# A change to a kernel

A Trainium2 kernel in raw Bass. Each change is traced through the code before it is run; then its result is given, and at the end why.

## The inputs

From the reference program:

~~~python
D_MODEL = 1024
BATCH = 1
SEQ = 256
DEPTH = 2
N_MIXERS = 2
N_CONV = (DEPTH + 1) // 2
N_ATTN = DEPTH // 2
CONV_WIDTH = 31
N_HEADS = 8
HEAD_DIM = D_MODEL // (2 * N_HEADS)
V_DIM = 2 * HEAD_DIM
Q_BLOCK = 128
NUM_BUCKETS = 32
MAX_EXACT = NUM_BUCKETS // 2
MAX_DISTANCE = 128
D_FF = int(math.ceil(8 * D_MODEL / 3 / 256) * 256)
PLE_DIM = 256
EPS = 1e-6
DEPTH_2 = 1
CHUNK = 64
SGU_BLOCK = 128
D_A = 1024
A_GROUPS = 8
A_GROUP_DIM = D_A // A_GROUPS
D_B = 1024
POOL_WINDOWS = (2, 4, 8, 16)
B_GROUPS = len(POOL_WINDOWS)
B_GROUP_DIM = D_B // B_GROUPS
D_C = 1024
CONV_WIDTH_2 = 3
N_BRANCH = 3
SPLIT_SIZES = (D_A, D_A, D_A, D_B, D_B, D_C, D_C, D_C, D_C, N_BRANCH * D_MODEL)
N_IN = sum(SPLIT_SIZES)
SPLIT_OFFSETS = tuple(int(o) for o in np.cumsum(SPLIT_SIZES)[:-1])
RMS_EPS = 1e-6
LN_EPS = 1e-5
_drawn_inputs = setup_inputs
def setup_inputs(seed=0):
    out = dict(first_inputs(seed))
    for name, value in second_inputs(seed + 1).items():
        if name != "x":
            out[name + "_2"] = value
    return out
def setup_inputs(seed=0):
    import zlib
    import numpy as np
    out = dict(_drawn_inputs(seed))
    spreads = {}
    factors = {'conv_b_pw1': 3.064,
     'conv_ln_b': 3.394,
     'attn_q_norm_g': 2.681,
     'attn_k_norm_g': 2.743,
     'attn_lambda_k2': 4.135,
     'ple_norm_g': 5.14,
     'sgu_ln_g_2': 8.0,
     'sgu_ln_b_2': 48.807,
     'sgu_b_2': 8.0,
     'pool_b_2': 8.0,
     'pool_scale_2': 3.62,
     'conv_b_2': 50.073,
     'attn_lambda_k1': 2.856}
    for name, (base, spread) in spreads.items():
        noise = np.random.default_rng([zlib.crc32(name.encode()), seed]).standard_normal(out[name].shape)
        drawn = base * np.exp(spread * noise) if base else spread * noise
        out[name] = __import__('jax').numpy.asarray(drawn.astype(out[name].dtype))
    for name, factor in factors.items():
        out[name] = (out[name] * factor).astype(out[name].dtype)
    return out
~~~

## The kernel

This version passes the check below. Parts that the changes do not touch are left out, as marked.

~~~python
import math
from contextlib import ExitStack
import numpy as np
import concourse.bass as bass
from concourse import mybir
F32 = mybir.dt.float32
F32R = mybir.dt.float32r
I32 = mybir.dt.int32
ALU = mybir.AluOpType
ACT = mybir.ActivationFunctionType
AX = mybir.AxisListType.X
P = 128
SEQ, D = 256, 1024
TT = SEQ // P
KB = D // P
DFF = 2816
# ... lines 17 to 26 left out
HALF = 2048
RAW, SPLIT = 4, 3
GU = DFF // 256
DIRECT = (1, 4)
# ... lines 31 to 100 stand in the diff
                  ("ffn_g1", 8), ("ple_g0", 8), ("ple_g1", 8), ("attn_g", 8), ("norm_g2", 8), ("c3_w", 24),
                  ("c3_b", 8), ("q_g", 1), ("k_g", 1), ("sub_g", 1), ("sgu_b", 8), ("dw_w", 8 * TAPS), ("dw_q", 4 * 32)]:
    PCOL[_name] = PCOLS
    PCOLS += _n
CONV_PE = 4
PW_ORDER = (0, 4, 1, 5, 2, 6, 7, 3)
POOL_LO = (*range(2, 11), G["ple0"] + 1, G["ple1"] + 1)
PW_AT = {f: q for q, f in enumerate(PW_ORDER)}
PADDED = 288
LANE, QUADS, ROUNDS = 32, 4, 8
SPREAD = 4 * (ROUNDS - 1) + SEQ
HELD_PIECE = 13
def build(nc, ws, x_tok, p_feat, par, rows, lam_rows, rel, onehot, sgu_w, pool_m, toep, u_scr, out):
    ctx = ExitStack()
    with ctx:
# ... lines 116 to 119 left out
        raw = sb("raw", [P, RAW, HALF])
# ... lines 121 to 123 left out
        x_hi = sb("x_hi", [P, KB, SEQ], F32R)
        x_lo = sb("x_lo", [P, KB, SEQ], F32R)
        z_hi = sb("z_hi", [P, KB, SEQ], F32R)
        z_lo = sb("z_lo", [P, KB, SEQ], F32R)
        q_hi = sb("q_hi", [P, 4, 4, P], F32R)
        q_lo = sb("q_lo", [P, 4, 4, P], F32R)
        prm = sb("prm", [P, PCOLS])
        ident = sb("ident", [P, P])
        ones = sb("ones", [P, P])
        st = sb("st", [P, 96])
        st2 = sb("st2", [P, 64])
# ... lines 135 to 140 left out
        arena = sb("arena", [P, NA])
        banks = [ctx.enter_context(nc.psum_tensor(f"bank{b}", [P, 512], F32)) for b in range(8)]
        def view(off, *dims):
            n = int(np.prod(dims))
            assert off + n <= NA
            v = arena[:, off:off + n]
            if len(dims) == 1:
                return v
            names = "abcd"[:len(dims)]
            return v.rearrange(f"p ({' '.join(names)}) -> p {' '.join(names)}",
                               **{c: d for c, d in zip(names, dims)})
# ... lines 152 to 169 left out
        one_32nd = st[:, 86:87]
        y_diag = wide[:, 2, :].rearrange("p (t c) -> p t c", t=TT)
        pp = view(15616, TT, D)
# ... lines 173 to 179 stand in the diff
        x_f32 = view(9216, KB, SEQ)
        gate_t = view(2048, 2, 512)
        prod_t = view(3072, 2, 512)
# ... lines 183 to 196 left out
        av = view(2048, TT, D)
        au = view(4096, TT, D)
        az = view(6144, TT, D)
# ... lines 200 to 221 left out
        raw_loaded = [sem(f"raw_loaded{s}") for s in range(RAW)]
        hi_done, lo_done, w_used = sem("hi_done"), sem("lo_done"), sem("w_used")
# ... lines 224 to 227 left out
        def S(name):
            if name not in ev:
                ev[name] = sem(name)
            return ev[name]
        def lo_ready(eng, g):
            if g == 0:
                eng.wait_ge(S("first_lo_b"), 1)
            elif g in POOL_LO:
                eng.wait_ge(S("lo_pool"), POOL_LO.index(g) + 1)
            else:
                eng.wait_ge(lo_done, g - len([p for p in POOL_LO if p < g]))
# ... lines 239 to 244 left out
        def operand(o):
            if o in SUM_OF_OP:
                return sums[:, SUM_SLOT[SUM_OF_OP[o][2]], :]
            return raw[:, PIECE_OF[o] % RAW, :]
        def loaded(eng, p):
# ... lines 250 to 258 stand in the diff
        jobs = {}
        job_no = {}
        block = ctx.enter_context(nc.Block())
        @block.sync
        def _(sp):
            for t in range(TT):
                sp.dma_start(h[:, t, :], x_tok[t * P:(t + 1) * P, :]).then_inc(S(f"ld_h{t}"), 16)
            sp.dma_start(prm[:, :], par).then_inc(S("ld_par"), 16)
            sp.dma_start(raw[:, 0, 0:D], ws[0][:, 0:D]).then_inc(S("raw_first"), 16)
            sp.dma_start(raw[:, 0, D:HALF], ws[0][:, D:HALF]).then_inc(raw_loaded[0], 16)
            for g in range(1, NPIECE):
                if g == RAW:
                    sp.dma_start(p_t0, p_feat[0]).then_inc(S("ld_p0"), 16)
# ... lines 272 to 281 stand in the diff
            for n_ in range(2):
                sp.wait_ge(S("out_ready_0"), n_ + 1)
                sp.dma_start(out[0:P, n_ * 512:(n_ + 1) * 512], av[:, 0, n_ * 512:(n_ + 1) * 512]).then_inc(S("stored"), 16)
            sp.wait_ge(S("out_left"), 1)
            sp.dma_start(out[P:2 * P, 0:512], av[:, 1, 0:512]).then_inc(S("stored"), 16)
            sp.wait_ge(S("stored"), 64)
# ... lines 288 to 291 left out
        def _(pe):
# ... lines 293 to 298 left out
            def end(key, b, ins, piece=None, release=None):
# ... lines 300 to 316 left out
            def passes(g, dst, a_hi, a_lo, t, ks, cols, first, last, wait_low):
# ... lines 318 to 328 left out
            def token_chunk(key, g0, a_hi, a_lo, ready=None, between=None, release=None, hooks={}, at=0):
                for a in range(2):
                    pe.wait_ge(hi_done, g0 + a + 1)
                    for t in range(TT):
                        b = at + t
                        if ready:
                            ready(a, t)
                        if a == 0:
                            begin(b)
                        ins = passes(g0 + a, banks[b][:, :], a_hi, a_lo, t, [4 * a + k for k in range(4)],
                                     [slice(k * 512, (k + 1) * 512) for k in range(4)], a == 0, a == 1, t == 0)
                        if a == 1:
                            end((key, t), b, ins, g0 + 1 if t == 1 else None, release(t) if release else None)
                        elif t == 1:
                            ins.then_inc(w_used, 1)
                        for step in hooks.get((a, t), ()):
                            step()
                    if a == 0 and between:
                        between()
# ... lines 348 to 368 left out
            def ready_from(m):
                def ready(a, t):
                    wait_job((m, a, t))
                return ready
# ... lines 373 to 410 left out
            def later(m, n):
                if m in DIRECT or m in BY_TILE:
                    return {(0, t): [lambda t=t: h_job(m, n, t)] for t in range(TT)}
                return {(0, 0): [lambda: h_jobs(m, n)]}
            def product(key, o, a_hi, a_lo, b, start, release):
                pe.wait_ge(hi_done, o + 1)
                begin(b)
                for j, (a_part, w_part) in enumerate(((a_hi, w_hi), (a_lo, w_hi), (a_hi, w_lo))):
                    if j == 2:
                        lo_ready(pe, o)
                    for k in range(4):
                        ins = pe.matmul(banks[b][:, :], a_part[:, k, :], w_part[:, o % SPLIT, k * 512:(k + 1) * 512],
                                        start=start and j == 0 and k == 0, stop=j == 2 and k == 3,
                                        skip_group_check=not start)
                end(key, b, ins, o, release)
            def ffn(layer, m):
                g0 = G[f"ffn{layer}"]
                t_bank = 3
                def hidden_job(i):
                    begin(t_bank)
                    for t in range(TT):
# ... lines 432 to 443 stand in the diff
                        for t in range(TT):
                            b = 4 + 2 * n + t
                            if first:
                                begin(b)
                            ins = passes(g, banks[b][:, :], z_hi, z_lo, t, [(2 * i + k) % KB for k in range(2)],
                                         [slice(k * D + n * 512, k * D + (n + 1) * 512) for k in range(2)],
                                         first, last, n == 0 and t == 0)
                            if last:
                                end(("ffn", layer, n, t), b, ins, g if n == 1 and t == 1 else None,
                                    (S("h_done"), 4 * (m + 1) + 2 * n + t + 1))
                            elif n == 1 and t == 1:
# ... lines 455 to 493 stand in the diff
                token_chunk(("ple", layer, 1), g0 + 2, x_hi, x_lo, between=lambda: h_jobs(m + 1, 0))
            def keep_warm(times, b):
                begin(b)
                for _ in range(times):
                    pe.transpose(banks[b][:, 0:P], ident[:, :], ident[:, :])
# ... lines 499 to 547 left out
            def pw1(f):
# ... lines 549 to 632 left out
            token_chunk(("pw2", 1), G["pw2"] + 2, z_hi, z_lo, between=lambda: h_jobs(0, 0), release=h_release(0, 1),
                        at=6)
# ... lines 635 to 662 left out
            def values(pair):
                def go():
# ... lines 665 to 667 left out
                    for i in range(2):
# ... lines 669 to 671 left out
                        t0, t1 = banks[b][:, i * P:(i + 1) * P], banks[b][:, (2 + i) * P:(3 + i) * P]
# ... lines 673 to 734 left out
            def job_ready(name):
                def ready(a, t):
# ... lines 737 to 740 left out
            for n in range(2):
                token_chunk(("wa", n), G["wa"] + 2 * n, z_hi, z_lo, ready=job_ready("ya") if n == 0 else None,
                            hooks={(0, 0): [y_jobs("ya", au, 1)]} if n == 0 else {})
# ... lines 744 to 779 left out
            for n in range(2):
                token_chunk(("wb", n), G["wb"] + 2 * n, z_hi, z_lo, ready=job_ready("yb") if n == 0 else None,
                            hooks={(0, 0): [y_jobs("yb", au, 1)]} if n == 0 else {})
# ... lines 783 to 792 left out
            for n in range(2):
                token_chunk(("wout", n), G["wout"] + 2 * n, x_hi, x_lo, ready=job_ready("merged") if n == 0 else None,
                            hooks={(0, 0): [y_jobs("merged", merged, 1)]} if n == 0 else {},
                            release=h_release(6, n))
        def take(eng, key):
            s, v, b, _ = filled[key]
            eng.wait_ge(s, v)
            return banks[b], bank_free[b]
# ... lines 801 to 803 left out
        def _(pool):
# ... lines 805 to 826 left out
            def build_taps(i):
                at = PCOL["dw_q"] + ROUNDS * QUADS * i
# ... lines 829 to 860 left out
            pool.tensor_tensor(y_part, y_part, y[:, 2, :], ALU.add).then_inc(S("y_part"), 1)
# ... lines 862 to 864 left out
            def biased(n_):
                for t in range(TT):
                    c = slice(n_ * 512, (n_ + 1) * 512)
                    pool.tensor_tensor(h[:, t, c], h[:, t, c], row_b2[:, c], ALU.add).then_inc(S("h_biased"), 1)
# ... lines 869 to 876 left out
            pool.tensor_tensor(st[:, 84:86], st[:, 82:84], st2[:, 56:58], ALU.pow).then_inc(S("y_r"), 1)
# ... lines 878 to 885 left out
            def h_factor(m):
# ... lines 887 to 890 left out
                pool.tensor_tensor(st2[:, 2 * m:2 * m + 2], st2[:, 58:60], st2[:, 56:58], ALU.pow).then_inc(S("r_done"), 1)
            def input_sums(m):
# ... lines 893 to 900 left out
                link(pool.tensor_tensor(q_f32[:, 2, :, :], q_f32[:, 1, :, :], a12, ALU.add))
                pool.tensor_tensor(q_f32[:, 3, :, :], a11, a21, ALU.subtract).then_inc(S("q_sums"), 1)
                pool.wait_ge(S("q_hi"), layer + 1)
                pool.wait_ge(S("q_sums"), layer + 1)
# ... lines 905 to 943 stand in the diff
            low(G["ple0"] + 1)
            h_factor(1)
            h_factor(2)
            for n_ in range(4):
                pool.wait_ge(S("qk_ss"), 2 * n_ + 2)
                c = slice(16 + 16 * (n_ % 2), 32 + 16 * (n_ % 2))
                link(pool.tensor_scalar(qk_v, st[:, c], 1.0 / HD, EPS, ALU.mult, ALU.add))
                pool.tensor_tensor(st2[:, c], qk_v, st2[:, 56:57].to_broadcast([P, 16]), ALU.pow).then_inc(S("qk_r"), 1)
            for n_ in range(2):
# ... lines 953 to 955 left out
                pool.tensor_tensor(st2[:, c], st2[:, c], st2[:, 56:57].to_broadcast([P, 8]), ALU.pow).then_inc(S("o_r"), 1)
# ... lines 957 to 967 left out
            pool.wait_ge(S("r_done"), 6)
# ... lines 969 to 980 left out
            for t in range(TT):
                pool.wait_ge(S("h_ss"), 27 + t)
                link(pool.tensor_tensor(st[:, 8 + t:9 + t], st2[:, 58 + t:59 + t], st[:, 2 + t:3 + t], ALU.add))
                pool.tensor_tensor(st2[:, 12 + t:13 + t], st[:, 8 + t:9 + t], st2[:, 56:57], ALU.pow).then_inc(S("out_r"), 1)
        @block.scalar
        def _(act):
# ... lines 987 to 995 left out
            def ahead(g):
                feed(g + SPLIT - 1)
# ... lines 998 to 1008 left out
            def scaled_hi(m, n, t, gname):
                bank, _ = take(act, ("tr", m, n, t))
# ... lines 1011 to 1024 left out
            def plain_hi(key, dst, k0, w):
                bank, _ = take(act, ("tr",) + key)
                src = bank[:, :].rearrange("p (k c) -> p k c", k=4)
                act.activation(dst[:, k0:k0 + 4, w], src, ACT.Copy).then_inc(S("t_hi"), 1)
            def ffn(layer, m, gname):
                g0 = G[f"ffn{layer}"]
                def hidden_hi(i):
                    bank, _ = take(act, ("tr", "hid", layer, i))
                    k0 = (2 * i) % KB
                    act.activation(z_hi[:, k0:k0 + 2, :], bank[:, :].rearrange("p (k s) -> p k s", k=2),
                                   ACT.Copy).then_inc(S("t_hi"), 1)
                def gated(i, t, src):
                    n = MADE_NO[layer, i, t]
                    if n > 2:
# ... lines 1039 to 1050 stand in the diff
                    for t in range(TT):
                        bank, _ = take(act, (("gu", layer, i), t))
                        gated(i, t, bank[:, 0:256])
                        if i == 0 and t == 0:
                            ahead(g + 1)
                    if i == 0:
# ... lines 1057 to 1102 stand in the diff
                h_stats(m + 1, 0)
                scaled_hi(m + 1, 1, 0, gname)
                h_stats(m + 1, 1)
# ... lines 1106 to 1108 left out
            def ple(layer, m):
                g0 = G[f"ple{layer}"]
                for n in range(2):
# ... lines 1112 to 1116 left out
                    for t in range(TT):
                        bank, free = take(act, (("ple", layer, n), t))
                        if n == 0 and t == 0:
                            act.wait_ge(S("r_done"), m + 1)
                        if n:
                            act.wait_ge(S("gate_used"), 4 * layer + t + 1)
                        act.activation(gate_t[:, t, :], bank[:, :], ACT.Sigmoid,
                                       scale=st2[:, 2 * m + t:2 * m + t + 1]).then_inc(free, 1)
# ... lines 1125 to 1146 left out
            act.activation(w_hi[:, 0, 0:D], raw[:, 0, 0:D], ACT.Copy).then_inc(S("first_hi"), 1)
# ... lines 1148 to 1150 left out
            act.activation(w_hi[:, 0, D:HALF], raw[:, 0, D:HALF], ACT.Copy).then_inc(hi_done, 1)
            fed[0] = 1
            feed(1)
            def sigmoid(f):
                q = PW_AT[f]
                bank, _ = take(act, ("pw1", f))
# ... lines 1157 to 1160 left out
            def conv_out(f):
                bank, _ = take(act, ("conv", f))
# ... lines 1163 to 1178 left out
            bank, _ = take(act, "bias")
# ... lines 1180 to 1287 left out
            def o_hi(n):
                for t in range(TT):
                    bank, _ = take(act, ("tr", "o", n, t))
# ... lines 1291 to 1380 left out
            for n in range(2):
                if n:
                    for w in range(4):
                        bank, _ = take(act, ("pool", w))
# ... lines 1385 to 1450 left out
        def _(dve):
# ... lines 1452 to 1466 left out
            def ahead(g):
                feed(g + SPLIT - 1)
            def rsqrt(src, v, yy, tmp, scale, eps, done, fill={}):
# ... lines 1470 to 1478 left out
                at = [0] * len(src)
                for j, step in enumerate(steps):
                    for i in range(len(src)):
                        if j:
                            dve.wait_ge(dve_step, at[i])
# ... lines 1484 to 1537 left out
            def ffn(layer, m, gname):
                g0 = G[f"ffn{layer}"]
                def hidden_lo(i):
                    bank, free = take(dve, ("tr", "hid", layer, i))
                    k0 = (2 * i) % KB
                    hi_count[0] += 1
                    dve.wait_ge(S("t_hi"), hi_count[0])
                    dve.tensor_tensor(z_lo[:, k0:k0 + 2, :], bank[:, :].rearrange("p (k s) -> p k s", k=2),
                                      z_hi[:, k0:k0 + 2, :].bitcast(F32), ALU.subtract).then_inc(free, 1)
# ... lines 1547 to 1589 stand in the diff
                    u_3, _ = take(dve, ("p7", n))
# ... lines 1591 to 1610 stand in the diff
                add_h(("ffn", layer, 1, 0), 1, 0)
                scaled_lo(m + 1, 0, 1, gname)
                add_h(("ffn", layer, 1, 1), 1, 1)
# ... lines 1614 to 1616 left out
            def add_h(key, n, t):
                bank, free = take(dve, key)
                hs = h[:, t, n * 512:(n + 1) * 512]
                dve.tensor_tensor(hs, hs, bank[:, :], ALU.add).then_inc(S("h_done"), 1)
            def ple(layer, m, gname):
                g0 = G[f"ple{layer}"]
                for n in range(2):
# ... lines 1624 to 1627 left out
                    for t in range(TT):
# ... lines 1629 to 1632 left out
                        dve.tensor_tensor(h[:, t, c], h[:, t, c], prod_t[:, t, :], ALU.add).then_inc(S("h_done"), 1)
# ... lines 1634 to 1640 left out
            dve.tensor_reduce(lanes, ident[:, :].rearrange("p (s c) -> p c s", s=QUADS), AX, ALU.add).then_inc(S("lanes"), 1)
            dve.wait_ge(S("x_r"), 1)
            dve.tensor_scalar(x_s[:, 0, :], h[:, 0, :], st2[:, 48:49], None, ALU.mult).then_inc(S("x_scaled_0"), 1)
            dve.wait_ge(S("x_r"), 2)
            for n_ in range(2):
                c = slice(n_ * 512, (n_ + 1) * 512)
                dve.tensor_scalar(x_s[:, 1, c], h[:, 1, c], st2[:, 49:50], None, ALU.mult).then_inc(S("x_scaled_1"), 1)
# ... lines 1648 to 1661 left out
            def gated(f):
                q = PW_AT[f]
                bank, free = take(dve, ("pw1", f))
                dve.wait_ge(S("sig"), q + 1)
                if f == CONV_PE + 3:
                    dve.wait_ge(S("u_out"), 16)
                dve.scalar_tensor_tensor(out=u_pad[:, slot[f], TAPS - 1:TAPS - 1 + SEQ], in0=bank[:, 0:SEQ], scalar=col("b_a", f),
                                         in1=sig[:, q % 2, :], op0=ALU.add, op1=ALU.mult).then_inc(S("u"), 1)
            def taps_on_vector(f, side):
                last = [0, 0]
# ... lines 1672 to 1674 left out
                sums = (banks[6][:, 0:SEQ], banks[6][:, SEQ:2 * SEQ])
# ... lines 1676 to 1772 left out
            def masked(hd):
# ... lines 1774 to 1776 left out
                for c in range(2):
                    bank, _ = take(dve, ("lg", hd, c))
# ... lines 1779 to 1974 left out
            for j in range(KB):
# ... lines 1976 to 1990 left out
                bank, _ = take(dve, ("cc", j, 1))
# ... lines 1992 to 2017 left out
            dve.tensor_scalar(av[:, 1, 0:512], av[:, 1, 0:512], st2[:, 13:14], None, ALU.mult).then_inc(S("out_left"), 1)
# ... lines 2019 to 2023 left out
def constants():
# ... lines 2025 to 2033 left out
    pm = np.zeros((P, 4, 384), np.float32)
# ... lines 2035 to 2037 left out
    return onehot, pm
def kernel(**inputs):
# ... lines 2040 to 2055 stand in the diff
                ws[PIECE_OF[G[name] + 2 * i + k]] = rows_cols(w, 4 * k, 4, slice(i * 512, (i + 1) * 512))
    pw1 = a["conv_w_pw1"][0]
    for q, f in enumerate(PW_ORDER):
        ws[PIECE_OF[G["pw1"] + q]] = rows_cols(pw1, 0, KB, slice(f * P, (f + 1) * P), slice(D + f * P, D + (f + 1) * P))
    chunks("pw2", a["conv_w_pw2"][0])
    for l in range(2):
        ws[PIECE_OF[G[f"proj{l}"]]] = rows_cols(a["ple_w_proj"][l], 0, 2, slice(0, D))
        chunks(f"ple{l}", a["ple_w_gate"][l])
        g0 = G[f"ffn{l}"]
        both = np.stack([a["ffn_w_gate"][l].reshape(D, GU, 256), a["ffn_w_up"][l].reshape(D, GU, 256)], 2)             .reshape(D, GU * 512)
# ... lines 2066 to 2072 stand in the diff
        for k in range(2):
            ws[PIECE_OF[G["qkv"] + 2 * i + k]] = rows_cols(qkv, 4 * k, 4, slice(c, c + 512))
    chunks("wo", a["attn_w_o"][0])
    w_in = a["w_in_2"][0]
    for name, i in [("au", 0), ("av", 1), ("az", 2), ("bp", 3), ("bz", 4), ("ga", 9), ("gb", 10), ("gc", 11)]:
        chunks(name, w_in[:, i * D:(i + 1) * D])
    for j in range(KB):
        for k, (one, two) in enumerate([(5, 7), (6, 8)]):
# ... lines 2081 to 2134 left out
~~~

## The check

Each version is built for the chip and then run in the instruction-level simulator with its race detector on. The run must end, and the outputs must be finite and agree with the reference within bounds. A version can fail by a data race, a semaphore race, a deadlock, NaN or inf, wrong values, a read of memory that it has not written, or a refusal by the build. The simulator fills memory that was never written with NaN and refuses most reads of bytes that still belong to an earlier tile.

## Change 1, to the kernel above

~~~diff
--- before.py
+++ after.py
@@ -31,70 +31,47 @@
 BY_TILE = (2, 5)
 PAIRED = (0, 3)
 BLOCKS = ((0, 1), (1, 2), (2, 4), (4, 6), (6, 8))
-PLAIN, PAIRS = 3, 4
-FFN_OPS = 2 * PLAIN + 1 + 9 * PAIRS + 2
-STREAM = [("pw1", 8), ("proj0", 1), ("pw2", 4), ("ffn0", FFN_OPS), ("ple0", 4), ("qkv", 12), ("proj1", 1),
-          ("wo", 4), ("ffn1", FFN_OPS), ("ple1", 4), ("av", 4), ("au", 4), ("az", 4), ("ga", 4), ("wa", 4),
+STEPS = (0, 1, (2, 3), 4, (5, 6), 7, (8, 9), 10)
+PAIRS = [s for s in STEPS if isinstance(s, tuple)]
+NPAIR = len(PAIRS)
+WITHIN = {(2, 3): (0, 1), (5, 6): (2, 4), (8, 9): (5, 7)}
+BEHIND = {4: (3,), 7: (6,), 10: (9, 8, 10)}
+TURNED = {(2, 3): (1, None), (5, 6): (2, 4), (8, 9): (5, 7), 1: (0,), 4: (3,), 7: (6,), 10: (9,)}
+LAST_DOWN = BEHIND[10][-1]
+FFN_ORDER = []
+for _step in STEPS:
+    if isinstance(_step, tuple):
+        FFN_ORDER += [(_step, "B11"), (_step, "T1"), (_step, "T2"), (_step, "B22"), ("down", WITHIN[_step][0]),
+                      (_step, "B21"), (_step, "T4"), ("down", WITHIN[_step][1]), (_step, "T3")]
+    else:
+        FFN_ORDER += [("gu", _step, 0), ("gu", _step, 1)] + [("down", i) for i in BEHIND.get(_step, ())]
+FFN_AT = {key: o for o, key in enumerate(FFN_ORDER)}
+STREAM = [("pw1", 8), ("proj0", 1), ("pw2", 4), ("ffn0", len(FFN_ORDER)), ("ple0", 4), ("qkv", 12), ("proj1", 1),
+          ("wo", 4), ("ffn1", len(FFN_ORDER)), ("ple1", 4), ("av", 4), ("au", 4), ("az", 4), ("ga", 4), ("wa", 4),
           ("bp", 4), ("bz", 4), ("poolw", 1), ("gb", 4), ("wb", 4), ("cc", 16), ("gc", 4), ("wc", 4),
           ("wout", 4)]
 G, NOP = {}, 0
 for _name, _n in STREAM:
     G[_name] = NOP
     NOP += _n
-PAIR_OPS = ("B11", "T1", "T2", "B22", "even", "B21", "T4", "odd", "T3")
-PAIR_OPS_END = ("B11", "T1", "T2", "B22", "B21", "T4", "even", "T3", "odd")
-def pair_at(q, name):
-    return 2 * PLAIN + 1 + 9 * q + (PAIR_OPS_END if q == PAIRS - 1 else PAIR_OPS).index(name)
-def pair_chunks(q):
-    return PLAIN + 2 * q, PLAIN + 2 * q + 1
-DOWN_AT = {0: 2 * PLAIN, GU - 1: FFN_OPS - 2, GU - 2: FFN_OPS - 1}
-for _q in range(PAIRS):
-    DOWN_AT[PLAIN + 2 * _q - 2] = pair_at(_q, "odd")
-    DOWN_AT[PLAIN + 2 * _q - 1] = pair_at(_q, "even")
-def ffn_pieces():
-    order = list(range(2 * PLAIN + 1))
-    for q in range(PAIRS):
-        if q:
-            order += [pair_at(q, "B11"), ("B12", q), pair_at(q - 1, "odd"), pair_at(q, "B22")]
-        else:
-            order += [pair_at(q, "B11"), ("B12", q), pair_at(q, "B22")]
-        if q == PAIRS - 1:
-            order += [pair_at(q, "B21"), pair_at(q, "even"), pair_at(q, "odd")]
-        else:
-            order += [pair_at(q, "even"), pair_at(q, "B21")]
-    return order + [FFN_OPS - 2, FFN_OPS - 1]
-PIECES = []
-for _name, _n in STREAM:
-    if _name.startswith("ffn"):
-        PIECES += [("B12", int(_name[3]), p[1]) if isinstance(p, tuple) else G[_name] + p for p in ffn_pieces()]
-    else:
-        PIECES += [G[_name] + k for k in range(_n)]
+def ffn_at(layer, *key):
+    return G[f"ffn{layer}"] + FFN_AT[key]
+SUM_OF_OP = {ffn_at(layer, p, name): (layer, p, name) for layer in range(2) for p in PAIRS
+             for name in ("T1", "T2", "T3", "T4")}
+PIECES = [o for o in range(NOP) if o not in SUM_OF_OP]
 NPIECE = len(PIECES)
-PIECE_OF = {key: p for p, key in enumerate(PIECES)}
-SUMS = []
-for _layer in range(2):
-    SUMS += [(_layer, 0, "T1"), (_layer, 0, "T4"), (_layer, 0, "T2")]
-    for _q in range(PAIRS):
-        SUMS.append((_layer, _q, "T3"))
-        if _q < PAIRS - 1:
-            SUMS += [(_layer, _q + 1, "T1"), (_layer, _q + 1, "T4"), (_layer, _q + 1, "T2")]
-SUM_NO = {key: i + 1 for i, key in enumerate(SUMS)}
+PIECE_OF = {o: p for p, o in enumerate(PIECES)}
+B12_ROW = {(layer, p): NPIECE + NPAIR * layer + i for layer in range(2) for i, p in enumerate(PAIRS)}
 SUM_SLOT = {"T1": 0, "T2": 1, "T3": 1, "T4": 2}
-SUM_OF_OP = {G[f"ffn{layer}"] + pair_at(q, name): (layer, q, name) for layer, q, name in SUMS}
-PARTS = {"T1": ("B11", "B12"), "T2": ("T1", "B22"), "T3": ("T2", "B21"), "T4": ("B12", "B22")}
-def piece_of_part(layer, q, name):
-    return PIECE_OF[("B12", layer, q)] if name == "B12" else PIECE_OF[G[f"ffn{layer}"] + pair_at(q, name)]
-LAST_SUM = {}
-for _key in SUMS:
-    for _part in PARTS[_key[2]]:
-        if _part[0] == "B":
-            LAST_SUM[piece_of_part(*_key[:2], _part)] = SUM_NO[_key]
+def pair_no(layer, p):
+    return NPAIR * layer + PAIRS.index(p) + 1
 MADE = []
 for _layer in range(2):
-    MADE += [(_layer, i, t) for i in range(PLAIN) for t in range(TT)]
-    for _q in range(PAIRS):
-        _odd, _even = pair_chunks(_q)
-        MADE += [(_layer, _even, 0), (_layer, _odd, 0), (_layer, _even, 1), (_layer, _odd, 1)]
+    for _step in STEPS:
+        if isinstance(_step, tuple):
+            MADE += [(_layer, _step[1], 0), (_layer, _step[0], 0), (_layer, _step[1], 1), (_layer, _step[0], 1)]
+        else:
+            MADE += [(_layer, _step, t) for t in range(TT)]
 MADE_NO = {key: i + 1 for i, key in enumerate(MADE)}
 PCOL, PCOLS = {}, 0
 for _name, _n in [("conv_g", 8), ("b_a", 8), ("b_g", 8), ("dw_b", 8), ("ln_g", 8), ("ln_b", 8), ("ffn_g0", 8),
@@ -173,7 +150,7 @@
         stage = view(0, 2, 512)
         stage_x = view(0, 4, 512)
         silu_t = view(1024, 2, 256)
-        hids = [view(1536, 2, 256), view(3584, 2, 256)]
+        hids = [view(1536, 2, 256), view(3584, 2, 256), view(11264, 2, 256)]
         c_11, c_22, c_12 = view(2048, 512), view(2560, 512), view(3072, 512)
         sums = view(5120, 3, HALF)
         q_f32 = view(5120, 4, 4, P)
@@ -250,9 +227,20 @@
             eng.wait_ge(raw_loaded[p % RAW], 16 * (p // RAW + 1))
         def operand_there(eng, o):
             if o in SUM_OF_OP:
-                eng.wait_ge(S("sums"), SUM_NO[SUM_OF_OP[o]])
+                layer, p, name = SUM_OF_OP[o]
+                sum_there(eng, layer, p, name)
             else:
                 loaded(eng, PIECE_OF[o])
+        def sum_there(eng, layer, p, name):
+            n = pair_no(layer, p)
+            if name == "T1":
+                eng.wait_ge(S("t1_in"), 32 * n)
+            elif name == "T4":
+                eng.wait_ge(S("t4_in"), 32 * n)
+            elif name == "T2":
+                eng.wait_ge(S("t2"), n)
+            else:
+                eng.wait_ge(S("t3"), n)
         def col(name, i=0, n=1):
             return prm[:, PCOL[name] + i:PCOL[name] + i + n]
         filled = {}
@@ -272,10 +260,14 @@
                 if g == 20:
                     sp.dma_start(p_t1[:, :, :], p_feat[1]).then_inc(S("ld_p1"), 16)
                 if g >= RAW:
-                    if not isinstance(PIECES[g - RAW], tuple):
-                        lo_ready(sp, PIECES[g - RAW])
-                    if g - RAW in LAST_SUM:
-                        sp.wait_ge(S("sums"), LAST_SUM[g - RAW])
+                    old = PIECES[g - RAW]
+                    lo_ready(sp, old)
+                    for layer in range(2):
+                        for p in PAIRS:
+                            if old == ffn_at(layer, p, "B22"):
+                                sum_there(sp, layer, p, "T2")
+                            if old == ffn_at(layer, p, "B21"):
+                                sum_there(sp, layer, p, "T3")
                 if g == HELD_PIECE:
                     sp.wait_ge(S("ld_u0"), 128)
                 sp.dma_start(raw[:, g % RAW, :], ws[g]).then_inc(raw_loaded[g % RAW], 16)
@@ -432,12 +424,12 @@
                         pe.wait_ge(S("hidden"), MADE_NO[layer, i, t])
                         for k in range(2):
                             ins = pe.transpose(banks[t_bank][:, k * SEQ + t * P:k * SEQ + (t + 1) * P],
-                                               hids[i % 2][:, t, k * P:(k + 1) * P], ident[:, :])
+                                               hids[i % 3][:, t, k * P:(k + 1) * P], ident[:, :])
                     end(("tr", "hid", layer, i), t_bank, ins)
                     jobs[("hid", layer, i)] = released[t_bank]
                 def down(i):
-                    g = g0 + DOWN_AT[i]
-                    first, last = i == 0, i == GU - 2
+                    g = ffn_at(layer, "down", i)
+                    first, last = i == 0, i == LAST_DOWN
                     wait_job(("hid", layer, i))
                     pe.wait_ge(hi_done, g + 1)
                     for n in range(2):
@@ -455,39 +447,45 @@
                                 ins.then_inc(w_used, 1)
                             if last and (n, t) in ((0, 1), (1, 0)):
                                 h_job(m + 1, 0, n)
-                for i in range(PLAIN):
-                    token_chunk(("gu", layer, i), g0 + 2 * i, x_hi, x_lo, ready=ready_from(m) if i == 0 else None,
+                t0, t1 = slice(0, P), slice(P, 2 * P)
+                def of_x(k, t):
+                    return x_hi[:, 4 * k:4 * k + 4, t], x_lo[:, 4 * k:4 * k + 4, t]
+                def of_q(j):
+                    return q_hi[:, j, :, :], q_lo[:, j, :, :]
+                def single(i):
+                    token_chunk(("gu", layer, i), ffn_at(layer, "gu", i, 0), x_hi, x_lo,
+                                ready=ready_from(m) if i == 0 else None, at=1 if i > 1 else 0,
                                 release=lambda t: (S("hidden"), MADE_NO[layer, i, t]),
-                                between=(lambda: hidden_job(0)) if i == 1 else None, hooks=later(m, 1) if i == 0 else {})
-                down(0)
-                pe.wait_ge(S("q_lo"), layer + 1)
-                for q in range(PAIRS):
-                    odd, even = pair_chunks(q)
-                    n = PAIRS * layer + q + 1
-                    b1, b2, b4 = (0, 2, 1) if q % 2 == 0 else (2, 0, 1)
-                    t0, t1 = slice(0, P), slice(P, 2 * P)
-                    at = {name: g0 + pair_at(q, name) for name in PAIR_OPS}
-                    def of_x(k, t):
-                        return x_hi[:, 4 * k:4 * k + 4, t], x_lo[:, 4 * k:4 * k + 4, t]
-                    def of_q(j):
-                        return q_hi[:, j, :, :], q_lo[:, j, :, :]
-                    product(("p1", n), at["B11"], *of_x(0, t0), b1, True, (S("c_11"), 2 * n - 1))
-                    hidden_job(odd - 1)
-                    product(("p5", n), at["T1"], *of_q(0), b4, True, (S("c_22"), 2 * n - 1))
-                    product(("p6", n), at["T2"], *of_q(1), b1, False, (S("c_12"), 2 * n - 1))
-                    hidden_job(odd - 2)
-                    product(("p3", n), at["B22"], *of_q(2), b4, False, (S("c_12"), 2 * n))
-                    if q < PAIRS - 1:
-                        down(odd - 1)
-                    product(("p2", n), at["B21"], *of_x(1, t0), b2, True, (S("c_11"), 2 * n))
-                    product(("p7", n), at["T4"], *of_q(3), b1, False, (S("c_22"), 2 * n))
-                    down(odd - 2 if q < PAIRS - 1 else odd - 1)
-                    product(("p4", n), at["T3"], *of_x(1, t1), b1, False, (S("hidden"), MADE_NO[layer, odd, 1]))
-                hidden_job(GU - 1)
-                down(GU - 4)
-                hidden_job(GU - 2)
-                down(GU - 1)
-                down(GU - 2)
+                                between=(lambda: hidden_job(TURNED[i][0])) if i else None,
+                                hooks=later(m, 1) if i == 0 else {})
+                    for j, k in enumerate(BEHIND.get(i, ())):
+                        if j:
+                            hidden_job(k)
+                        down(k)
+                def pair(p):
+                    one, two = p
+                    n = pair_no(layer, p)
+                    if n == NPAIR * layer + 1:
+                        pe.wait_ge(S("q_lo"), layer + 1)
+                    b1, b2, b4 = 0, 2, 1
+                    turned, within = TURNED[p], WITHIN[p]
+                    product(("p1", n), ffn_at(layer, p, "B11"), *of_x(0, t0), b1, True, (S("c_11"), 2 * n - 1))
+                    hidden_job(turned[0])
+                    product(("p5", n), ffn_at(layer, p, "T1"), *of_q(0), b4, True, (S("c_22"), 2 * n - 1))
+                    product(("p6", n), ffn_at(layer, p, "T2"), *of_q(1), b1, False, (S("c_12"), 2 * n - 1))
+                    if turned[1] is not None:
+                        hidden_job(turned[1])
+                    product(("p3", n), ffn_at(layer, p, "B22"), *of_q(2), b4, False, (S("c_12"), 2 * n))
+                    down(within[0])
+                    product(("p2", n), ffn_at(layer, p, "B21"), *of_x(1, t0), b2, True, (S("c_11"), 2 * n))
+                    product(("p7", n), ffn_at(layer, p, "T4"), *of_q(3), b1, False, (S("c_22"), 2 * n))
+                    down(within[1])
+                    product(("p4", n), ffn_at(layer, p, "T3"), *of_x(1, t1), b1, False, (S("hidden"), MADE_NO[layer, one, 1]))
+                for step in STEPS:
+                    if isinstance(step, tuple):
+                        pair(step)
+                    else:
+                        single(step)
             def ple(layer, m):
                 g0 = G[f"ple{layer}"]
                 token_chunk(("ple", layer, 0), g0, x_hi, x_lo, ready=ready_from(m), hooks=later(m, 1))
@@ -905,39 +903,26 @@
                 pool.tensor_tensor(flat4(q_lo), flat4(q_f32), flat4(q_hi).bitcast(F32), ALU.subtract).then_inc(S("q_lo"), 1)
             def flat4(z):
                 return z.rearrange("p i k c -> p (i k c)")
-            def weight_sum(layer, q, name):
-                g0 = G[f"ffn{layer}"]
-                one, two = PARTS[name]
-                if name == "T1":
-                    if q:
-                        lo_ready(pool, g0 + pair_at(q - 1, "T1"))
+            def weight_sums(layer):
+                for i, p in enumerate(PAIRS):
+                    n = pair_no(layer, p)
+                    b12 = ws[B12_ROW[layer, p]]
+                    if i:
+                        lo_ready(pool, ffn_at(layer, PAIRS[i - 1], "T1"))
                     else:
                         pool.wait_ge(S("q_lo"), layer + 1)
-                elif name == "T4":
-                    if q:
-                        lo_ready(pool, g0 + pair_at(q - 1, "T4"))
+                    pool.dma_start(sums[:, 0, :], ws[PIECE_OF[ffn_at(layer, p, "B11")]]).then_inc(S("t1_in"), 16)
+                    if i:
+                        lo_ready(pool, ffn_at(layer, PAIRS[i - 1], "T4"))
                     else:
                         for n_ in range(2):
                             for t in range(TT):
                                 pool.wait_ge(*jobs[(PAIRED[layer], n_, t)])
-                elif name == "T2":
-                    if q:
-                        lo_ready(pool, g0 + pair_at(q - 1, "T3"))
-                else:
-                    lo_ready(pool, g0 + pair_at(q, "T2"))
-                if one[0] == "B":
-                    loaded(pool, piece_of_part(layer, q, one))
-                    first = raw[:, piece_of_part(layer, q, one) % RAW, :]
-                else:
-                    pool.wait_ge(S("sums"), SUM_NO[layer, q, one])
-                    first = sums[:, SUM_SLOT[one], :]
-                loaded(pool, piece_of_part(layer, q, two))
-                pool.tensor_tensor(sums[:, SUM_SLOT[name], :], first, raw[:, piece_of_part(layer, q, two) % RAW, :],
-                                   ALU.add).then_inc(S("sums"), 1)
-            def weight_sums(layer):
-                for key in SUMS:
-                    if key[0] == layer:
-                        weight_sum(*key)
+                    pool.dma_start(sums[:, 2, :], b12).then_inc(S("t4_in"), 16)
+                    pool.wait_ge(S("t1_in"), 32 * n - 16)
+                    pool.dma_start(sums[:, 0, :], b12, accum_op=ALU.add).then_inc(S("t1_in"), 16)
+                    pool.wait_ge(S("t4_in"), 32 * n - 16)
+                    pool.dma_start(sums[:, 2, :], ws[PIECE_OF[ffn_at(layer, p, "B22")]], accum_op=ALU.add)                         .then_inc(S("t4_in"), 16)
             h_factor(0)
             input_sums(0)
             weight_sums(0)
@@ -1039,12 +1024,14 @@
                         act.wait_ge(S("hidden"), n - 2)
                     act.activation(silu_t[:, n % 2, :], src, ACT.Silu, scale=st2[:, 2 * m + t:2 * m + t + 1]) \
                        .then_inc(S("silu"), 1)
-                for i in range(PLAIN):
-                    g = g0 + 2 * i
+                left = []
+                def single(i):
+                    g = ffn_at(layer, "gu", i, 0)
                     ahead(g)
-                    if i == 1:
-                        hidden_hi(0)
+                    while left:
+                        left.pop()()
                     if i:
+                        hidden_hi(TURNED[i][0])
                         ahead(g + 1)
                     else:
                         act.wait_ge(S("r_done"), m + 1)
@@ -1057,46 +1044,47 @@
                         act.wait_ge(S("q_sums"), layer + 1)
                         act.activation(q_hi.rearrange("p i k c -> p (i k c)"), q_f32.rearrange("p i k c -> p (i k c)"),
                                        ACT.Copy).then_inc(S("q_hi"), 1)
-                ahead(g0 + DOWN_AT[0])
-                for q in range(PAIRS):
-                    odd, even = pair_chunks(q)
-                    n = PAIRS * layer + q + 1
-                    end, o = q == PAIRS - 1, g0 + pair_at(q, "B11")
+                    for j, k in enumerate(BEHIND.get(i, ())):
+                        if j:
+                            hidden_hi(k)
+                        ahead(ffn_at(layer, "down", k))
+                def pair(p):
+                    one, two = p
+                    n, o = pair_no(layer, p), ffn_at(layer, p, "B11")
+                    turned = TURNED[p]
                     ahead(o)
-                    if q:
-                        bank, _ = take(act, ("p4", n - 1))
-                        gated(odd - 2, 1, bank[:, 0:256])
                     bank, _ = take(act, ("p1", n))
                     act.activation(c_11, bank[:, :], ACT.Copy).then_inc(S("c_11"), 1)
                     ahead(o + 1)
-                    hidden_hi(odd - 1)
+                    hidden_hi(turned[0])
                     bank, _ = take(act, ("p5", n))
                     act.activation(c_22, bank[:, :], ACT.Copy).then_inc(S("c_22"), 1)
                     ahead(o + 2)
-                    hidden_hi(odd - 2)
+                    if turned[1] is not None:
+                        hidden_hi(turned[1])
                     bank, _ = take(act, ("p6", n))
                     act.activation(c_12, bank[:, :], ACT.Copy).then_inc(S("c_12"), 1)
                     ahead(o + 3)
                     ahead(o + 4)
                     act.wait_ge(S("c_12"), 2 * n)
-                    gated(even, 0, c_12[:, 0:256])
+                    gated(two, 0, c_12[:, 0:256])
                     ahead(o + 5)
-                    if not end:
-                        ahead(o + 6)
+                    ahead(o + 6)
                     act.wait_ge(S("c_11"), 2 * n)
-                    gated(odd, 0, c_11[:, 0:256])
+                    gated(one, 0, c_11[:, 0:256])
                     act.wait_ge(S("c_22"), 2 * n)
-                    gated(even, 1, c_22[:, 0:256])
-                    if end:
-                        ahead(o + 6)
+                    gated(two, 1, c_22[:, 0:256])
                     ahead(o + 7)
-                    if end:
+                    ahead(o + 8)
+                    def last_quarter():
                         bank, _ = take(act, ("p4", n))
-                        gated(odd, 1, bank[:, 0:256])
-                        hidden_hi(GU - 1)
-                    ahead(o + 8)
-                hidden_hi(GU - 2)
-                ahead(g0 + DOWN_AT[GU - 2])
+                        gated(one, 1, bank[:, 0:256])
+                    left.append(last_quarter)
+                for step in STEPS:
+                    if isinstance(step, tuple):
+                        pair(step)
+                    else:
+                        single(step)
                 scaled_hi(m + 1, 0, 0, gname)
                 scaled_hi(m + 1, 0, 1, gname)
                 feed(G[f"ple{layer}"] + 2)
@@ -1547,43 +1535,62 @@
                 def gated(i, t, up):
                     n = MADE_NO[layer, i, t]
                     dve.wait_ge(S("silu"), n)
-                    dve.scalar_tensor_tensor(out=hids[i % 2][:, t, :], in0=up, scalar=st2[:, 2 * m + t:2 * m + t + 1],
+                    dve.scalar_tensor_tensor(out=hids[i % 3][:, t, :], in0=up, scalar=st2[:, 2 * m + t:2 * m + t + 1],
                                              in1=silu_t[:, n % 2, :], op0=ALU.mult, op1=ALU.mult).then_inc(S("hidden"), 1)
-                dve.wait_ge(S("r_done"), m + 1)
-                for i in range(PLAIN):
-                    g = g0 + 2 * i
+                left = []
+                def second_sum(p):
+                    n = pair_no(layer, p)
+                    if PAIRS.index(p):
+                        lo_ready(dve, ffn_at(layer, PAIRS[PAIRS.index(p) - 1], "T3"))
+                    sum_there(dve, layer, p, "T1")
+                    g = PIECE_OF[ffn_at(layer, p, "B22")]
+                    loaded(dve, g)
+                    dve.tensor_tensor(sums[:, 1, :], sums[:, 0, :], raw[:, g % RAW, :], ALU.add).then_inc(S("t2"), 1)
+                def third_sum(p):
+                    n = pair_no(layer, p)
+                    lo_ready(dve, ffn_at(layer, p, "T2"))
+                    g = PIECE_OF[ffn_at(layer, p, "B21")]
+                    loaded(dve, g)
+                    dve.tensor_tensor(sums[:, 1, :], sums[:, 1, :], raw[:, g % RAW, :], ALU.add).then_inc(S("t3"), 1)
+                def single(i):
+                    g = ffn_at(layer, "gu", i, 0)
                     ahead(g)
-                    if i == 1:
-                        hidden_lo(0)
+                    while left:
+                        left.pop()()
                     if i:
+                        hidden_lo(TURNED[i][0])
                         ahead(g + 1)
                     for t in range(TT):
                         bank, _ = take(dve, (("gu", layer, i), t))
                         gated(i, t, bank[:, 256:512])
                         if i == 0 and t == 0:
                             ahead(g + 1)
-                ahead(g0 + DOWN_AT[0])
-                for q in range(PAIRS):
-                    odd, even = pair_chunks(q)
-                    n = PAIRS * layer + q + 1
-                    end, o = q == PAIRS - 1, g0 + pair_at(q, "B11")
+                    after = STEPS[STEPS.index(i) + 1] if i < GU - 1 else None
+                    if isinstance(after, tuple):
+                        second_sum(after)
+                    for j, k in enumerate(BEHIND.get(i, ())):
+                        if j:
+                            hidden_lo(k)
+                        ahead(ffn_at(layer, "down", k))
+                def pair(p):
+                    one, two = p
+                    n, o = pair_no(layer, p), ffn_at(layer, p, "B11")
+                    turned = TURNED[p]
                     ahead(o)
-                    if q:
-                        bank, _ = take(dve, ("p4", n - 1))
-                        gated(odd - 2, 1, bank[:, 256:512])
-                    hidden_lo(odd - 1)
+                    hidden_lo(turned[0])
                     ahead(o + 1)
                     ahead(o + 2)
-                    hidden_lo(odd - 2)
+                    if turned[1] is not None:
+                        hidden_lo(turned[1])
                     p_53, _ = take(dve, ("p3", n))
                     dve.wait_ge(S("c_12"), 2 * n - 1)
                     dve.tensor_tensor(c_12, p_53[:, :], c_12, ALU.subtract).then_inc(S("c_12"), 1)
                     ahead(o + 3)
                     dve.wait_ge(S("c_12"), 2 * n)
-                    gated(even, 0, c_12[:, 256:512])
+                    gated(two, 0, c_12[:, 256:512])
+                    third_sum(p)
                     ahead(o + 4)
-                    if not end:
-                        ahead(o + 5)
+                    ahead(o + 5)
                     p_2, _ = take(dve, ("p2", n))
                     dve.wait_ge(S("c_11"), 2 * n - 1)
                     dve.tensor_tensor(c_11, p_2[:, :], c_11, ALU.add).then_inc(S("c_11"), 1)
@@ -1591,20 +1598,22 @@
                     dve.wait_ge(S("c_22"), 2 * n - 1)
                     dve.tensor_tensor(c_22, c_22, u_3[:, :], ALU.subtract).then_inc(S("c_22"), 1)
                     dve.wait_ge(S("c_11"), 2 * n)
-                    gated(odd, 0, c_11[:, 256:512])
-                    ahead(o + (5 if end else 6))
+                    gated(one, 0, c_11[:, 256:512])
+                    ahead(o + 6)
                     dve.wait_ge(S("c_22"), 2 * n)
-                    gated(even, 1, c_22[:, 256:512])
-                    if end:
-                        ahead(o + 6)
+                    gated(two, 1, c_22[:, 256:512])
                     ahead(o + 7)
-                    if end:
+                    ahead(o + 8)
+                    def last_quarter():
                         bank, _ = take(dve, ("p4", n))
-                        gated(odd, 1, bank[:, 256:512])
-                        hidden_lo(GU - 1)
-                    ahead(o + 8)
-                hidden_lo(GU - 2)
-                ahead(g0 + DOWN_AT[GU - 2])
+                        gated(one, 1, bank[:, 256:512])
+                    left.append(last_quarter)
+                dve.wait_ge(S("r_done"), m + 1)
+                for step in STEPS:
+                    if isinstance(step, tuple):
+                        pair(step)
+                    else:
+                        single(step)
                 add_h(("ffn", layer, 0, 0), 0, 0)
                 add_h(("ffn", layer, 0, 1), 0, 1)
                 scaled_lo(m + 1, 0, 0, gname)
@@ -2040,16 +2049,17 @@
     import concourse.bacc as bacc
     from concourse.bass_utils import run_bass_kernel_spmd
     a = {k: np.asarray(v) for k, v in inputs.items()}
-    ws = np.empty((NPIECE, P, HALF), np.float32)
+    ws = np.empty((NPIECE + 2 * NPAIR, P, HALF), np.float32)
     def rows_cols(w, k0, nk, *cols):
         b = w[k0 * P:(k0 + nk) * P].reshape(nk, P, -1)
         parts = [b[:, :, c] for c in cols]
         return np.concatenate(parts, axis=2).transpose(1, 0, 2).reshape(P, -1)
     def gu_piece(layer, i, k):
-        if i < PLAIN:
-            return PIECE_OF[G[f"ffn{layer}"] + 2 * i + k]
-        q, second = divmod(i - PLAIN, 2)
-        return piece_of_part(layer, q, f"B{k + 1}{second + 1}")
+        for p in PAIRS:
+            if i in p:
+                name = f"B{k + 1}{p.index(i) + 1}"
+                return B12_ROW[layer, p] if name == "B12" else PIECE_OF[ffn_at(layer, p, name)]
+        return PIECE_OF[ffn_at(layer, "gu", i, k)]
     def chunks(name, w):
         for i in range(w.shape[1] // 512):
             for k in range(2):
@@ -2066,7 +2076,7 @@
         for i in range(GU):
             for k in range(2):
                 ws[gu_piece(l, i, k)] = rows_cols(both, 4 * k, 4, slice(i * 512, (i + 1) * 512))
-            ws[PIECE_OF[g0 + DOWN_AT[i]]] = rows_cols(a["ffn_w_down"][l], 2 * i, 2, slice(0, D))
+            ws[PIECE_OF[ffn_at(l, "down", i)]] = rows_cols(a["ffn_w_down"][l], 2 * i, 2, slice(0, D))
     qkv = a["attn_w_qkv"][0]
     order = [m * D + hg * 512 for m, hg in ((0, 0), (1, 0), (0, 1), (1, 1), (2, 0), (2, 1))]
     for i, c in enumerate(order):
~~~

### Trace

1. The hunks, in order.
- Constants: `STEPS`, `WITHIN`, `BEHIND`, `TURNED` and `FFN_ORDER` replace the old pair layout. B12 pieces move to extra rows of `ws`.
- `hids` gains a third buffer at arena 11264..11776.
- `operand_there` and the new `sum_there` use semaphores `t1_in`, `t4_in`, `t2` and `t3` in place of `sums`.
- Sync: reuse of a `raw` slot waits for T2 behind B22 and for T3 behind B21.
- PE: `single` and `pair`, banks 0 to 2, `hids[i % 3]`.
- Pool: T1 and T4 become a copy DMA and an accumulating DMA into `sums[:, 0]` and `sums[:, 2]`.
- Scalar and vector: `single`, `pair`, and a deferred `last_quarter`. The vector engine makes T2 and T3 in `sums[:, 1]`.
- Host: `ws` has `NPIECE + 2 * NPAIR` rows, filled through `gu_piece`.

2. The order by offset in a layer is as follows.
- gu0 0,1; gu1 2,3.
- Pair (2,3): B11 4, T1 5, T2 6, B22 7, down0 8, B21 9, T4 10, down1 11, T3 12.
- gu4 13,14; down3 15.
- Pair (5,6): B11 16, T1 17, T2 18, B22 19, down2 20, B21 21, T4 22, down4 23, T3 24.
- gu7 25,26; down6 27.
- Pair (8,9): 28..36.
- gu10 37,38; down9 39; down8 40; down10 41.

Each of the 11 down chunks occurs once, the first is 0 and `LAST_DOWN` is 10. That agrees with `first, last = i == 0, i == LAST_DOWN`.

3. Do three `hids` buffers get reused too soon? The vector engine rewrites buffer i%3 in `gated(i)` and proves the old transposes done in `hidden_lo(i-3)`. For i = 3, `hidden_lo(0)` ran in `single(1)`. For 5, `hidden_lo(2)` opens the same pair. For 8, `hidden_lo(5)` does. For 10, `hidden_lo(7)` ran in pair (8,9). All reuses are covered. Whether anything else lives at 11264..11776 is in left-out lines; of the printed views, `sums` and `x_f32` both end at 11264.

4. Do the `z_hi` slots (i mod 4) hold? Hidden order is 0,1,3,2,4,6,5,7,9,8,10. `hidden_job(4)` follows `down(0)` on PE, 6 follows `down(2)`, 5 follows `down(1)`, 7 follows `down(3)`, 9 follows `down(5)`, 8 follows `down(4)`, 10 follows `down(6)`. The Trainium skill (TensorE page) states that matmuls start and complete in program order, so the transposes' signal covers the earlier reads.

5. Banks: pair uses 0, 1 and 2, later singles use 1 and 2. p4's bank 0 is released by `hidden` at `MADE_NO[layer, one, 1]`, which `last_quarter` reaches at the head of the next single. The `MADE` order (two,0), (one,0), (two,1), (one,1), then the single matches `gated` on both engines. No cycle shows: `hidden_job(3)` needs (3,0) and (3,1), made before the deferred quarter.

6. Raw slots: local pieces are gu00, gu01, gu10, gu11, B11, B22, down0, B21, and so on. B22 is local piece 5 and its load waits for the low part of piece 1, already made when `second_sum` waits for it. For pair 2, B22 is piece 13 and waits on gu4's first (op 13), fed by `feed(13)` earlier. Sync's T2 and T3 waits guard the sum reads of B22 and B21.

7. The accumulating DMA: it is issued from the Pool queue, and the Trainium skill (DMA page) restricts accumulate to that path and requires the earlier DMA's semaphore first. `pool.wait_ge(S("t1_in"), 32 * n - 16)` supplies it: 16 for pair 1, then 32 when complete. The next pair's copy waits on the low part of the previous T1, which itself required 32, so two transfers never share the count in flight.

8. Once filled, slot 0 is read by three parties: the high conversion, the low conversion, and now the vector engine's `second_sum`, through `sums[:, 1, :], sums[:, 0, :], raw[...]`. It is rewritten for the next pair by `pool.dma_start(sums[:, 0, :], ...)` behind only `lo_ready(pool, ffn_at(layer, PAIRS[i - 1], "T1"))`. Does that low part come after `second_sum` on the vector queue?

9. `ahead(g)` is `feed(g + SPLIT - 1)`, i.e. `feed(g + 2)`. The body of `feed` is left out, but `fed[0] = 1` followed by `feed(1)` only makes sense if op 1 is included. For pair (5,6), `single(4)` has g = 13, so `ahead(14)` feeds through 16. T1 is 17, fed by `ahead(15)` in the `BEHIND` loop after `second_sum`. Covered there. Pair (8,9): `ahead(26)` feeds through 28, T1 is 29, also after.

10. Pair (2,3) differs, because step 1 has no down behind it. `single(1)` has g = 2: `ahead(2)` feeds through 4, then `ahead(3)` feeds through 5, which is T1. Then come two `gated(1, t)`, each waiting for gu1's matmuls, and only afterwards `second_sum((2, 3))`. So `lo_done` for T1 is signalled before slot 0 is read for T2.

11. Is the Pool held by something else? After `lo_ready` for T1 of pair 1 there is no wait on `t2`. Before it, it waits for `t1_in` 16 and `t4_in` 16 of pair 1, met by its own DMAs. With those met it copies the B11 of pair (5,6) into `sums[:, 0, :]` while the vector engine may not have begun, or be within, its read of T1. `second_sum` waits `t1_in >= 32`, a lower bound that a later 48 also meets. Nothing orders the read before the DMA write. In the old code the Pool made T2 itself, so its own program order plus the sum semaphores covered this reader; that cover went with `weight_sum`.

12. The remaining slots: slot 1 is rewritten by `third_sum` after the low part of T2, and by the next `second_sum` after T3's, both on the vector engine. Once filled, slot 2 has only the conversions as readers, guarded by T4's low part. For pair 1, slot 1's first write follows `t1_in` 32, whose second DMA the Pool issues after its `jobs` waits, as before.

13. Weighing: the only fault found is the unordered pair in slot 0 between the copy for pair 2 and the vector engine's T2 sum of pair 1. It recurs in both layers. Wrong values could follow, but the race detector should meet the unordered access first. The forecast is a data race; the one reservation is the unseen body of the vector `feed`.

Verdict before the run: it fails with a data race (chance of passing: 10 in 100).

### Result

The version failed with a data race.

~~~text
RaceCondition: Single-core race (core 0)
WRITE(arena) without proper synchronization with prior op READ(arena) which is DVE instruction #204, but this WRITE is only synchronized with DVE instructions through #201. The current op is SDMA packets on SWDGE queue 0 (qPoolDynamic) engines 0,1,2,3,4,5,6,7,8,9,10,11,12,13,14,15 (#11 on engine 0).
Prior Instruction I-8590 : DVE TensorTensor wait:S[raw_loaded2]>=80 out=[dt.float32@arena_set+7168:[[17664, 128], [1, 2048]]] in=[dt.float32@arena_set+5120:[[17664, 128], [1, 2048]], dt.float32@raw_set+4096:[[8192, 128], [1, 2048]]] op=AluOpType.add  update:S[t2]++1
Current Instruction I-6576 :  PL DMACopy wait:S[lo_done]>=9 out=[dt.float32@arena_set+5120:[[17664, 128], [1, 2048]]] in=[dt.float32@in_ws_set+6553600:[[2048, 128], [1, 2048]]] queue=qPoolDynamic mode=Copy oob_is_err=True cce_op=AluOpType.bypass single_packet=False ant_dge_precooked=False  update:S[t1_in]+=16
~~~

## Trying a fix

Steps 10 and 11 found this fault. The current op is the Pool copy into `sums[:, 0, :]` (`arena_set+5120`, waiting `lo_done>=9`); the prior op is DVE #204, the `second_sum` that updates `t2`, while the copy is ordered only behind DVE #201. A `t2` wait supplies that order.

~~~diff
--- before.py
+++ after.py
@@ -910,4 +910,5 @@
                     if i:
                         lo_ready(pool, ffn_at(layer, PAIRS[i - 1], "T1"))
+                        pool.wait_ge(S("t2"), n - 1)
                     else:
                         pool.wait_ge(S("q_lo"), layer + 1)
~~~

`t2` reaches n - 1 when the previous pair's T2 sum has finished reading slot 0, so both the copy and its later `t1_in` increment follow that read. No cycle shows: that sum needs only the previous T1, the previous pair's B22 and earlier low parts. The remaining risk is a fault that the early stop hid, above all the third `hids` buffer at 11264 over a left-out arena view. Chance of passing: 62 in 100.

The patched version passed the check.

The patched version passed, so the simulator finds no race left there; it was not run on a chip. The patch cures the fault and keeps the rest of the change. For pair (8,9) the wait adds nothing if step 9's inference about the left-out body of `feed` is right. The forecast's "that sum needs only the previous T1, the previous pair's B22 and earlier low parts" is false: on the vector queue the sum for pair (2,3) also follows two `gated(1, t)`, which wait for gu1's matmuls. The risk it names at 11264 guessed at left-out lines.

## Why change 1 failed

Bytes that a compute engine reads may be refilled by a DMA only after each such reader has finished, and a wait on one reader covers another only where program order, a drain or a further wait puts that other one first. The Trainium skill (architecture page) calls unsynchronised concurrent access to the same memory a real hazard, so a chip could sum from overwritten weights; not run there. Before the change the Pool computed T2 itself, so its own program order plus the sum semaphores kept slot 0's next refill behind that read.

The trace in hindsight. Steps 8 to 11 decided it, step 10 above all, and they hold.

Steps 9 and 10 rested on an inference about the left-out body of `feed`; the result supports it for T1 of pair (2,3). Step 3 left open what else lies at 11264..11776, and step 13 named no second fault; the pass of the patched version settles both for the simulator. The claim that the fault recurs in layer 1 follows from the same code, but no message shows it, and no run tested that layer's wait alone.

To carry over. When a sum moves from the engine that refills its source buffer to another engine, list every reader of that buffer and check that the refill is ordered after each one's completion, by a wait of its own or through another ordered step. Here a wait on the low conversion covers `second_sum` only if the sum comes before that conversion on the vector queue for every pair whose slot is refilled, the first included.
